# A change to a kernel

A Trainium2 kernel in raw Bass. Each change is traced through the code before it is run; then its result is given, and at the end why.

## The inputs

From the reference program:

~~~python
D_MODEL = 1024
BATCH = 1
SEQ = 256
DEPTH = 4
N_MIXERS = 3
EPS = 1e-6
SB_HEAD_DIM = 64
SB_HEADS = D_MODEL // SB_HEAD_DIM
Q_BLOCK = 128
CHUNK = 128
SG_WIDTH = D_MODEL
SG_GROUPS = 8
SG_HEAD_DIM = SG_WIDTH // SG_GROUPS
SSM_GROUP = 16
SSM_GROUPS = D_MODEL // SSM_GROUP
SSM_STATE = 64
DT_MIN = 1e-3
DT_MAX = 1e-1
D_FF = 2816
CONV_K = 3
N_A = (DEPTH + 2) // 3
N_B = (DEPTH + 1) // 3
N_C = DEPTH // 3
DEPTH_2 = 1
HEAD_DIM = 64
ROPE_DIM = HEAD_DIM // 4
ROPE_THETA = 500000.0
NORM_EPS = 1e-6
ATTN_SCALE = HEAD_DIM ** -0.5
NSA_HEADS = 8
NSA_GROUPS = 2
NSA_REP = NSA_HEADS // NSA_GROUPS
CMP_LEN = 32
CMP_STRIDE = 16
CMP_HIDDEN = 256
SEL_BLOCK = 64
SEL_TOPN = 8
WINDOW = 512
WIN_QBLOCK = 128
NSA_QCHUNK = 64
MOBA_HEADS = 8
MOBA_BLOCK = 256
MOBA_TOPK = 3
MOBA_QCHUNK = 16
PAD_MULT = 256
D_FF_2 = ((-(-8 * D_MODEL // 3)) + 255) // 256 * 256
PLE_DIM = 256
IN_COLS = sum(IN_SPLITS)
IN_CUTS = tuple(int(c) for c in np.cumsum(IN_SPLITS)[:-1])
def setup_inputs(seed=0):
    out = dict(first_inputs(seed))
    for name, value in second_inputs(seed + 1).items():
        if name != "x":
            out[name + "_2"] = value
    return out
def setup_inputs(seed=0):
    import zlib
    import numpy as np
    out = dict(_drawn_inputs(seed))
    spreads = {}
    factors = {'sg_norm_g': 2.926,
     'ssm_lam_re': 8.0,
     'ssm_log_dt': 2.749,
     'ssm_b_re': 3.601,
     'ssm_b_im': 3.583,
     'ssm_c_re': 3.63,
     'ssm_c_im': 3.501,
     'ffn_conv_b': 4.392,
     'nsa_q_gain_2': 6.33,
     'nsa_kc_gain_2': 8.0,
     'nsa_ks_gain_2': 8.0,
     'nsa_kw_gain_2': 8.0,
     'nsa_pe_k_2': 8.0,
     'nsa_pe_v_2': 3.957,
     'moba_q_gain_2': 6.347,
     'moba_k_gain_2': 7.138,
     'g_ple_2': 3.645}
    for name, (base, spread) in spreads.items():
        noise = np.random.default_rng([zlib.crc32(name.encode()), seed]).standard_normal(out[name].shape)
        drawn = base * np.exp(spread * noise) if base else spread * noise
        out[name] = __import__('jax').numpy.asarray(drawn.astype(out[name].dtype))
    for name, factor in factors.items():
        out[name] = (out[name] * factor).astype(out[name].dtype)
    return out
~~~

## The kernel

This version passes the check below. Parts that the changes do not touch are left out, as marked.

~~~python
from contextlib import ExitStack
import numpy as np
import concourse.bass as bass
from concourse import mybir
ALU = mybir.AluOpType
ACT_F = mybir.ActivationFunctionType
AX = mybir.AxisListType
F32 = mybir.dt.float32
F32R = mybir.dt.float32r
I32 = mybir.dt.int32
P = 128
T = 256
D = 1024
KT = D // P
DFF = 2816
NB = DFF // 256
# ... lines 17 to 59 left out
    def up(self, name, *key, by=1):
        of = SEMAPHORE.get(name, name)
        n = self.count.get(of, 0) + by
        self.count[of] = n
        assert self.value.get((name, key), n if self.final else None) == (n if self.final else None), (name, key)
        self.value[name, key] = n
        return self.handle.get(of), by
    def on(self, name, *key):
        return SEMAPHORE.get(name, name), self.value[name, key] if self.final else 0
# ... lines 69 to 71 left out
    def then_inc(self, sem, by):
        return self
# ... lines 74 to 77 left out
    def wait_ge(self, name, value):
        if self.e is not None and self.seen.get(name, 0) < value:
            self.seen[name] = value
            self.e.wait_ge(self.sig.handle[name], value)
    def matmul(self, *a, **k):
        return NOP if self.e is None else self.e.matmul(*a, **k)
    def transpose(self, *a, **k):
        return NOP if self.e is None else self.e.transpose(*a, **k)
    def activation(self, *a, **k):
        return NOP if self.e is None else self.e.activation(*a, **k)
    def preload_act_table_set(self, *a, **k):
        return NOP if self.e is None else self.e.preload_act_table_set(*a, **k)
    def tensor_tensor(self, *a, **k):
        return NOP if self.e is None else self.e.tensor_tensor(*a, **k)
# ... lines 92 to 101 left out
    def tensor_copy(self, *a, **k):
        return NOP if self.e is None else self.e.tensor_copy(*a, **k)
# ... lines 104 to 125 left out
def weight_plan(A):
# ... lines 127 to 140 left out
    def ffn(l):
        up, dn = (A["ffn_w_up"][l], A["ffn_w_down"][l]) if l < 4 else (A["w_ffn_in_2"][0], A["w_ffn_out_2"][0])
        for blk in range(NB + 2):
            if blk < NB:
                for s in range(2):
                    tile(("up", l, s, blk), rows(up, 0, 8, s * DFF + blk * 256, s * DFF + (blk + 1) * 256), 8, 256)
# ... lines 147 to 182 left out
    stick("stick0", 0), ffn(0), gating(), ffn(1), s5(), ffn(2), stick("stick1", 1), ffn(3), second(), ffn(4), ple()
# ... lines 184 to 186 left out
class Net:
    def __init__(self, nc, A, out, stack):
        self.nc, self.A, self.out = nc, A, out
        self.sig = Signals()
        self.up, self.on = self.sig.up, self.sig.on
        def sb(name, shape, dt=F32):
            return stack.enter_context(nc.sbuf_tensor(name, shape, dt))
        self.raw = [sb(f"raw{i}", [P, 2048]) for i in range(NRAW)]
# ... lines 195 to 202 stand in the diff
        self.ar2 = sb("arena2", [P, 9216])
        self.ident = sb("ident", [P, P])
        self.ntri = sb("ntri", [P, P])
        self.nones = sb("nones", [P, P])
        self.gt = sb("gt", [P, 112])
        self.cv = sb("cv", [P, 704])
        self.sm = sb("sm", [P, 640])
        self.p2 = sb("p2", [P, 512])
# ... lines 211 to 217 stand in the diff
        self.index = {key: i for i, (key, _, _, _) in enumerate(self.plan)}
        self.jk = carve(self.ar, 8192, 2, D)
        self.cst = carve(self.ar2, 8192, 7, P)
        self.wsS = carve(self.ar2, 7168, 8, P)
# ... lines 222 to 230 left out
    def loads(self, sp):
        for i, (key, src, k, n) in enumerate(self.plan):
            if i >= NRAW:
                sp.wait_ge(*self.on("lo", i - NRAW))
            dst = self.raw[i % NRAW][:, 0:k * n].rearrange("p (k n) -> p k n", k=k)
# ... lines 236 to 238 left out
            else:
                sp.dma_start(dst, src).then_inc(*self.up(f"raw{i % NRAW}", i, by=16))
            if key == ("gv", 1, 1):
                self.bias_rows(sp)
    def cut_hi(self, ac, key, ahead=NHL - 1):
        last = min(self.index[key] + ahead, len(self.plan) - 1)
        while self.hi_done <= last:
            i = self.hi_done
            _, _, k, n = self.plan[i]
            if i == 0:
                ac.wait_ge(*self.on("raw_first"))
                ac.activation(self.whi[0][:, 0:1024], self.raw[0][:, 0:1024], ACT_F.Copy).then_inc(*self.up("hi_first"))
                ac.wait_ge(*self.on("raw0", 0))
                ac.activation(self.whi[0][:, 1024:2048], self.raw[0][:, 1024:2048], ACT_F.Copy).then_inc(*self.up("hi", 0))
                self.hi_done = 1
                continue
            ac.wait_ge(*self.on(f"raw{i % NRAW}", i))
            if i >= NHL:
                ac.wait_ge(*self.on("tile", *self.plan[i - NHL][0]))
            ac.activation(self.whi[i % NHL][:, 0:k * n], self.raw[i % NRAW][:, 0:k * n], ACT_F.Copy).then_inc(*self.up("hi", i))
            self.hi_done += 1
    def cut_lo(self, dv, key, ahead=NHL - 1):
        last = min(self.index[key] + ahead, len(self.plan) - 1)
        while self.lo_done <= last:
            i = self.lo_done
            _, _, k, n = self.plan[i]
            s = slice(0, k * n)
            if i == 0:
                dv.wait_ge(*self.on("hi_first"))
                dv.tensor_tensor(self.wlo[0][:, 0:1024], self.raw[0][:, 0:1024], self.whi[0][:, 0:1024].bitcast(F32),
                                 ALU.subtract).then_inc(*self.up("lo_first"))
                s = slice(1024, 2048)
            dv.wait_ge(*self.on("hi", i))
            dv.tensor_tensor(self.wlo[i % NHL][:, s], self.raw[i % NRAW][:, s], self.whi[i % NHL][:, s].bitcast(F32),
                             ALU.subtract).then_inc(*self.up("lo", i))
# ... lines 274 to 286 left out
    def feat_major(self, pe, w, m, nk, o, ah, al, k0=0, ol_of=None):
        for k in range(nk):
            if ol_of is not None:
                pe.wait_ge(*self.on("ol", ol_of, k0 + k))
# ... lines 291 to 300 stand in the diff
            for m in range(2):
                o, c = bank[:, m * 256:(m + 1) * 256], slice(m * P, (m + 1) * P)
                pe.matmul(o, w[0][:, k, c], self.xh[:, k, :], start=k == m == 0, stop=False, skip_group_check=True)
                pe.matmul(o, w[0][:, k, c], self.xl[:, k, :], start=False, stop=False, skip_group_check=True)
                ins = pe.matmul(o, w[1][:, k, c], self.xh[:, k, :], start=False, stop=k == KT - 1, skip_group_check=True)
        return ins
    def tok_major(self, pe, w, nk, k0, nK, ah, al, outs, n, xl_of=None):
        for k in range(nk):
            if xl_of is not None:
                pe.wait_ge(*self.on("xl", xl_of, max(k0 + k, 1)))
            for t in range(2):
                for j in range(len(outs[t])):
                    ts = slice(t * P, (t + 1) * P)
# ... lines 314 to 316 left out
    def into_residual(self, pe, w, k0, key, st, first, final):
        outs = [[self.B[4 + 2 * t + j][:, :] for j in range(2)] for t in range(2)]
        hi, lo = (self.xh, self.xl) if st == "second" else (self.oh, self.ol)
# ... lines 320 to 322 left out
        if final and st in self.RAW_AFTER:
            nxt = self.RAW_AFTER[st]
            for t, j in ((0, 0), (1, 0), (0, 1), (1, 1)):
                if t == j == 1:
                    pe.wait_ge(*self.on("x_new", nxt, 1, 0))
                    for tt in range(2):
                        self.raw_turn_pe(pe, nxt, tt, 0)
                part(0, t, j)
                ins = part(1, t, j)
                if (t, j) != (1, 1):
                    ins.then_inc(*self.up("sum", st, t, j))
            ins.then_inc(*self.up("tile", *key))
            return
        if final:
            for t in range(2):
                for j in range(2):
                    part(0, t, j)
                    ins = part(1, t, j)
                    if (t, j) != (1, 1):
                        ins.then_inc(*self.up("sum", st, t, j))
# ... lines 343 to 349 left out
    def add_residual(self, dv, st, nxt, key):
        if nxt in self.RAW:
            for t, j in ((0, 0), (1, 0), (0, 1), (1, 1)):
# ... lines 353 to 355 left out
                dv.wait_ge(*(self.on("tile", *key) if t == j == 1 else self.on("sum", st, t, j)))
# ... lines 357 to 359 left out
        for t in range(2):
            for j in range(2):
# ... lines 362 to 369 left out
                else:
                    dv.wait_ge(*self.on("sum", st, t, j))
# ... lines 372 to 381 left out
    def out_proj_pe(self, pe, st, i, more=()):
# ... lines 383 to 386 left out
        for k in (i,) if st == "second" else (2 * i, 2 * i + 1):
            pe.wait_ge(*self.on("ol", st, k))
        self.into_residual(pe, w, 2 * i, ("proj", st, i), st, i == 0, i == 3)
    def setup_pool(self, po):
# ... lines 391 to 394 left out
        po.memset(self.nones[:, :], -1.0).then_inc(*self.up("const", "nones"))
        po.wait_ge(*self.on("const", "nones"))
# ... lines 397 to 415 left out
    RAW = {"ffn2": 40, "ffn3": 56, "ffn4": 72}
# ... lines 417 to 419 left out
    def raw_turn_pe(self, pe, st, t, j):
        pe.wait_ge(*self.on("x_new", st, t, j))
        for kt in range(4 * j, 4 * j + 4):
            b, c = self.raw_at(st, kt)
            ins = pe.transpose(b[:, c + t * P:c + (t + 1) * P], self.x[:, t, kt * P:(kt + 1) * P], self.ident[:, :])
            if t:
                ins.then_inc(*self.up("x_turned", st, kt))
    def raw_high_act(self, ac, st, j):
        for kt in range(4 * j, 4 * j + 4):
            b, c = self.raw_at(st, kt)
            ac.wait_ge(*self.on("x_turned", st, kt | 1))
            ac.activation(self.xh[:, kt, :], b[:, c:c + 256], ACT_F.Copy, scale=self.gcol(self.RAW[st] + kt)).then_inc(*self.up("xh", st, kt))
    def raw_low_dve(self, dv, st, j):
        for kt in range(4 * j, 4 * j + 4):
            b, c = self.raw_at(st, kt)
            dv.wait_ge(*self.on("xh", st, kt | 1))
            dv.scalar_tensor_tensor(self.xl[:, kt, :], b[:, c:c + 256], self.gcol(self.RAW[st] + kt), self.xh[:, kt, :].bitcast(F32),
                                    ALU.mult, ALU.subtract).then_inc(*self.up("xl", st, kt))
    def raw_act(self, ac, st):
        ss = self.small("ss" + st, 5)
        ac.wait_ge(*self.on("gains2" if self.RAW[st] >= 64 else "gains"))
        def squares(t, j):
            c = slice(j * 512, (j + 1) * 512)
# ... lines 443 to 455 left out
    def raw_diag_dve(self, dv, st):
        rs, dg = self.small("rs" + st, 6), self.diag(st)
        for t in range(2):
            dv.wait_ge(*self.on("rstd", st, t))
            dv.tensor_scalar(dg[:, t, :], self.ident[:, :], rs[:, t:t + 1], -32.0, ALU.mult, ALU.mult).then_inc(*self.up("scaled", st, t))
# ... lines 461 to 467 stand in the diff
    NORM_BANKS = {"stick0": (4, 5, 0, 1, 2, 3, 6, 7), "stick1": (4, 5, 0, 1, 2, 3, 6, 7), "s5": (4, 5, 0, 1, 2, 3, 6, 7),
                  "ffn2": (0, 1, 4, 5, 6, 7, 2, 3), "ple": (4, 5, 6, 7)}
    def norm_banks(self, st):
        return self.NORM_BANKS.get(st, (0, 1, 2, 3, 4, 5, 6, 7))
    def turned_at(self, st, kt):
        banks = self.norm_banks(st)
        n = KT // len(banks)
# ... lines 475 to 479 left out
    def diag(self, st):
        return carve(self.ar, 2048, 2, P) if st == "second" else carve(self.ar, 8192, 2, P)
    def wait_x(self, e, st, t, j, half=False):
        if st == "stick0":
            e.wait_ge(*self.on(f"x_in{t}{j}"))
        elif half:
# ... lines 486 to 488 left out
    def norm_act(self, ac, st, gcol, more=None):
# ... lines 490 to 492 left out
        for t in range(2):
            for j in range(2):
                last = t == j == 1
                c = slice(j * 512, 768 if last else (j + 1) * 512)
# ... lines 497 to 505 left out
    def turned_act(self, ac, st, gcol):
# ... lines 507 to 510 left out
        for kt in range(KT):
            b, c = self.turned_at(st, kt)
            ac.wait_ge(*self.on("x_turned", st, kt // n))
            ac.activation(self.xh[:, kt, :], b[:, c:c + 256], ACT_F.Copy, scale=self.gcol(gcol + kt)).then_inc(*self.up("xh", st, kt))
# ... lines 515 to 541 left out
    def turned_dve(self, dv, st, gcol):
        n = KT // len(self.norm_banks(st))
        for kt in range(KT):
            b, c = self.turned_at(st, kt)
            dv.wait_ge(*self.on("xh", st, n * (kt // n) + n - 1))
            dv.scalar_tensor_tensor(self.xl[:, kt, :], b[:, c:c + 256], self.gcol(gcol + kt), self.xh[:, kt, :].bitcast(F32),
                                    ALU.mult, ALU.subtract).then_inc(*self.up("xl", st, kt))
    def norm_pe(self, pe, st):
# ... lines 550 to 554 left out
        for t in range(2):
            pe.wait_ge(*self.on("scaled", st, t))
            for kt in range(KT):
# ... lines 558 to 573 left out
    def up_scaled(self):
        return carve(self.ar, 4096, 4, 256)
    def up_bank(self, blk, s):
        return self.B[2 * (blk % 2) + s][:, :].rearrange("p (a b) -> p a b", b=256)
    def ffn_pe(self, pe, l, hook=None):
        st = f"ffn{l}"
        raw = st in self.RAW
        for blk in range(NB + 2):
# ... lines 582 to 591 stand in the diff
                        pe.wait_ge(*self.on("prep_out", l, PREP_BANKS[l, blk]))
                    if l == 1 and blk >= 6:
# ... lines 594 to 600 stand in the diff
                            ins = self.feat_major(pe, w, m, 8, self.up_bank(blk, s)[:, m, :], self.xh, self.xl)
                    ins.then_inc(*self.up("tile", "up", l, s, blk))
                    if hook and l == 1 and s == 0:
                        hook(blk)
            if raw and blk == 0:
                self.raw_scale_pe(pe, st)
            if hook and (l != 1 or blk >= NB):
                hook(blk)
            if blk >= 2:
# ... lines 610 to 616 stand in the diff
            if blk < NB:
                self.cut_hi(ac, ("up", l, 0, blk))
            if 1 <= blk <= NB:
                b, i = blk - 1, (blk - 1) % 3
                if l < 4:
                    gin = self.conv_buf(b)[:, 2:4, :]
                    ac.wait_ge(*self.on("up_out", l, b, 1))
                else:
                    gin = self.up_scaled()[:, 0:2, :]
                    ac.wait_ge(*self.on("up_scaled", l, b, 0))
                if b >= 2:
                    ac.wait_ge(*self.on("gated", l, b - 2))
                ac.activation(self.gate_buf(b), gin, ACT_F.Silu).then_inc(*self.up("silu", l, b))
                ac.wait_ge(*self.on("gated", l, b))
                if b >= 3:
                    ac.wait_ge(*self.on("tile", "dn", l, b - 3))
# ... lines 633 to 641 stand in the diff
                c = self.conv_buf(blk)
                if blk >= 2:
# ... lines 644 to 655 stand in the diff
        st = f"ffn{l}"
        raw = st in self.RAW
        for blk in range(NB + 2):
            if raw and blk == 0:
# ... lines 660 to 663 left out
            if blk < NB:
                self.cut_lo(dv, ("up", l, 0, blk))
            if 1 <= blk <= NB:
# ... lines 667 to 669 left out
                else:
                    ain = self.up_scaled()[:, 2:4, :]
                    dv.wait_ge(*self.on("up_scaled", l, b, 1))
                dv.wait_ge(*self.on("silu", l, b))
                p = self.prod_buf(b)
                dv.tensor_tensor(p, ain, self.gate_buf(b), ALU.mult).then_inc(*self.up("gated", l, b))
                dv.wait_ge(*self.on("oh_ffn", l, b))
                dv.tensor_tensor(self.ol[:, 2 * i:2 * i + 2, :], p, self.oh[:, 2 * i:2 * i + 2, :].bitcast(F32),
                                 ALU.subtract).then_inc(*self.up("ol_ffn", l, b))
# ... lines 679 to 691 stand in the diff
                c = self.conv_buf(blk)
                for sh in (1, 2):
                    for s in range(2):
                        up = self.up_scaled()[:, 2 * s:2 * s + 2, :] if raw else self.up_bank(blk, s)
                        dv.wait_ge(*(self.on("tap2", l, blk, s) if sh == 1 else self.on("tap1", l, blk, s)))
# ... lines 697 to 700 left out
                        ins.then_inc(*self.up("tap1" if sh == 1 else "up_out", l, blk, s))
            if blk >= 2:
                self.cut_lo(dv, ("dn", l, blk - 2), 2 if blk < NB + 1 else 1)
        self.add_residual(dv, st, nxt, ("dn", l, NB - 1))
# ... lines 705 to 717 left out
    def stick_pe(self, pe, st, early=None):
        qT, kT, v, (m_, _, w_) = self.stick_bufs()
        B = self.B
# ... lines 721 to 742 left out
        def scores(p):
# ... lines 744 to 750 left out
            for h in pair:
                pe.matmul(self.stick_z(h)[:, 256:384], kT[rows_of(h), p, P:T], qT[rows_of(h), p, P:T], start=False, stop=True,
                          skip_group_check=True).then_inc(*self.up("scores", st, h))
        def sums(h):
# ... lines 755 to 758 left out
            pe.matmul(z[:, 256:384], self.ntri[:, :], m[:, 256:384], start=False, stop=True,
                      skip_group_check=True).then_inc(*self.up("sums", st, h))
        def values(p):
# ... lines 762 to 768 left out
            elif 1 <= p < 5:
                pe.wait_ge(*self.on("ol", st, p - 1))
# ... lines 771 to 802 left out
    def stick_act(self, ac, st, early=None):
        qT, kT, v, (_, ln_, w_) = self.stick_bufs()
        B = self.B
        def qk(s, c):
# ... lines 807 to 809 left out
            if c == 0:
                ac.activation(qT[:, 2 * s:2 * s + 2, :], bv, ACT_F.Copy, scale=0.125).then_inc(*self.up("qk_out", st, s, c))
            else:
                ac.activation(kT[:, 2 * s:2 * s + 2, :], bv, ACT_F.Copy).then_inc(*self.up("qk_out", st, s, c))
        def fill(what, *key):
# ... lines 815 to 818 left out
            else:
                blk, s = key
                self.cut_hi(ac, ("v", st, blk, s))
                if s == 1:
                    ac.wait_ge(*self.on("tile", "v", st, blk, 1))
                    ac.activation(v[:, 0, blk * 512:(blk + 1) * 512], B[6][:, :], ACT_F.Copy).then_inc(*self.up("v_act", st, blk))
        def high(p):
            ac.wait_ge(*self.on("values", st, p))
            ac.activation(self.oh[:, p, :], self.stick_out(p)[:, 0:256], ACT_F.Copy).then_inc(*self.up("oh", st, p))
# ... lines 828 to 853 left out
    def stick_dve(self, dv, st, nxt, early=None):
        qT, kT, v, (m_, ln_, _) = self.stick_bufs()
        B = self.B
        def low(p):
            dv.wait_ge(*self.on("oh", st, p))
            dv.tensor_tensor(self.ol[:, p, :], self.stick_out(p)[:, 0:256], self.oh[:, p, :].bitcast(F32), ALU.subtract).then_inc(*self.up("ol", st, p))
# ... lines 860 to 897 left out
    def stick_pool(self, po, st, early=None):
        _, _, _, (m_, _, w_) = self.stick_bufs()
        def diag(v3):
            d = v3.rearrange("p (a b) -> p a b", b=P)[:, 0:3:2, :]
            return po.affine_select(out=d, in_=d, compare_op=ALU.is_gt, fill=0.0, base=0, pattern=[[0, 2], [1, P]], channel_multiplier=-1)
        for n in range(9):
            if n:
                for h in (2 * n - 2, 2 * n - 1):
                    po.wait_ge(*self.on("w_exp", st, h))
                    diag(w_[h % 4]).then_inc(*self.up("w_masked", st, h))
            if n < 8:
                for h in (2 * n, 2 * n + 1):
                    po.wait_ge(*self.on("m_sum", st, h))
                    diag(m_[h % 4]).then_inc(*self.up("m_masked", st, h))
# ... lines 912 to 935 left out
        B, cst = self.B, self.cst
# ... lines 937 to 958 left out
        B = self.B
# ... lines 960 to 982 left out
    def gating_pe(self, pe):
        _, vg, _, _, _ = self.gating_bufs()
        B = self.B
        for blk in range(2):
# ... lines 987 to 991 left out
        def spatial(g):
# ... lines 993 to 998 left out
            pe.matmul(b[:, P:T], vg[:, 1, g * P:(g + 1) * P], self.wsT[:, g, :], start=True, stop=True).then_inc(*self.up("spatial", g))
# ... lines 1000 to 1015 left out
        B, ss = self.B, self.small("ssg", 2)
        for blk in range(2):
# ... lines 1018 to 1049 left out
        for blk in range(2):
# ... lines 1051 to 1071 left out
            dv.tensor_tensor(self.ol[:, g, :], gbuf, self.oh[:, g, :].bitcast(F32), ALU.subtract).then_inc(*self.up("ol", "gate", g))
# ... lines 1073 to 1177 left out
        T, (m1, m2) = b["T"], b["tm"]
# ... lines 1179 to 1352 left out
                dv.tensor_copy(self.ar2[:, 4608:4704], self.B[0][:, 0:96]).then_inc(*self.up("prep_out", 0, 1))
# ... lines 1354 to 1395 left out
                    ins = dv.tensor_tensor(b["KT"][:, :, 3 - i, :].rearrange("p j (g h) -> p j g h", g=2),
                                           bv[:, :, i, :].unsqueeze(2).to_broadcast([P, 8, 2, 16]),
                                           par.unsqueeze(1).unsqueeze(3).to_broadcast([P, 8, 2, 16]), ALU.mult)
# ... lines 1399 to 1401 left out
                dv.tensor_tensor(b["KT"][:, :, 0, :], b["KT"][:, :, 0, :], b["DE"], ALU.add).then_inc(*self.up("s5_kd"))
# ... lines 1403 to 1425 left out
    def s5_pe(self, pe):
        U4, _, R = self.s5_bufs()
        B = self.B
# ... lines 1429 to 1470 left out
        def glu(hf, c, s):
# ... lines 1472 to 1478 left out
            pe.wait_ge(*self.on("ol", "s5", 2 * s + 1))
# ... lines 1480 to 1535 left out
    def s5_magnitudes(self, ac, j):
# ... lines 1537 to 1541 left out
        ac.activation(mg[:, :, :, 0], par6[:, 0:1].unsqueeze(2).to_broadcast([P, 4, 2]), ACT_F.Copy, scale=0.0).then_inc(*self.up("s5_mag", j))
# ... lines 1543 to 1560 left out
    def s5_act(self, ac):
        _, yT, R = self.s5_bufs()
        B = self.B
        def gelu(n):
            ac.wait_ge(*self.on("y", 2 * n + 1))
            if n:
                ac.wait_ge(*self.on("ol", "s5", n - 1))
            ac.activation(yT, B[2 + n % 2][:, :].rearrange("p (a b) -> p a b", b=256), ACT_F.Gelu_apprx_tanh).then_inc(*self.up("y_gelu", n))
            ac.wait_ge(*self.on("y_gelu", n))
            ac.activation(self.oh[:, 2 * n:2 * n + 2, :], yT, ACT_F.Copy).then_inc(*self.up("oh", "s5", n))
# ... lines 1571 to 1623 left out
    def s5_pool(self, po):
        U4, _, R = self.s5_bufs()
        par, _, _ = self.s5_masks()
        for j in range(4):
# ... lines 1628 to 1631 left out
            po.tensor_tensor(R["um"][j % 2].rearrange("p g q c -> p g (q c)"),
                             U4[:, j, :, :].rearrange("p q c -> p (q c)").unsqueeze(1).to_broadcast([P, 2, 256]),
                             par.unsqueeze(2).to_broadcast([P, 2, 256]), ALU.mult).then_inc(*self.up("u_masked", j))
    def s5_dve(self, dv, nxt):
        U4, yT, R = self.s5_bufs()
        mag4, B = self.s5_views()["mag4"], self.B
# ... lines 1638 to 1648 left out
        def turned(n):
# ... lines 1650 to 1654 left out
            dv.tensor_tensor(z[:, :, 1, :], t1[:, :, 1, :], t2[:, :, 0, :], ALU.subtract).then_inc(*self.up("z_in", n))
# ... lines 1656 to 1660 left out
        def turn_out(n):
# ... lines 1662 to 1667 left out
            dv.tensor_tensor(R["cz"][n % 2], z, tab[:, :, 0:1, :].to_broadcast([P, 4, 2, 64]), ALU.mult).then_inc(*self.up("cz", n))
        def low(n):
            dv.wait_ge(*self.on("oh", "s5", n))
            dv.tensor_tensor(self.ol[:, 2 * n:2 * n + 2, :], yT, self.oh[:, 2 * n:2 * n + 2, :].bitcast(F32),
                             ALU.subtract).then_inc(*self.up("ol", "s5", n))
# ... lines 1673 to 1719 left out
    def nsa_views(self):
        a2 = self.ar2
        v = {"CM": carve(a2, 5632, 3, P), "CM2": carve(a2, 6016, 2, 16), "GG": carve(a2, 6048, 6, 64), "ROT": carve(a2, 6432, 2, 2, 8),
             "ROTC": carve(a2, 6464, 2, 8), "REP": carve(a2, 6480, 8, 16), "BDM": carve(a2, 6608, 8), "DUP": carve(a2, 6624, 2, P),
             "PE_T": carve(a2, 6880, 2, 16), "W2": carve(a2, 6912, 2, 2, 64), "PST": carve(a2, 7168, 2, P), "BD": carve(a2, 7424, 8, 64),
             "KC": carve(a2, 7936, 2, 64), "VC": carve(a2, 8064, 2, 64), "KCT": carve(a2, 5376, 32), "HID": carve(a2, 8208, 2, 2, 30),
             "SCR": carve(a2, 8336, 256), "PS": carve(a2, 8600, 2, 256), "FG": carve(self.ar, 6144, D), "FG2": carve(self.ar, 7168, D)}
        for name, n in (("iv", 8), ("an", 24), ("sn", 24), ("cs", 24), ("rt", 24), ("pf", 3)):
            v[name] = self.small(name, n)
        v["pi"] = self.small("pi", 3).bitcast(I32)
        return v
    def nsa_prep_pool(self, po):
# ... lines 1732 to 1745 left out
        diag = CM[:, 0:3:2, :]
        po.affine_select(out=diag, in_=diag, compare_op=ALU.is_ge, fill=NEG, base=0, pattern=[[0, 2], [-1, P]], channel_multiplier=1)
# ... lines 1748 to 1765 left out
        po.dma_start(v["PS"], A["p_2"].rearrange("a b (t p) d -> p (a b t) d", p=P)).then_inc(*self.up("p_in", by=16))
# ... lines 1767 to 1770 left out
        po.dma_start(v["pi"][0:15, 2:3], pos[:, 31:T:16].rearrange("b c -> c b"), allow_slow_non_contiguous=True).then_inc(*self.up("pos_in1", by=16))
        po.wait_ge(*self.on("fg_in"))
        po.tensor_tensor(v["FG2"], v["FG"], v["FG"], ALU.mult).then_inc(*self.up("fg2", "square"))
        po.wait_ge(*self.on("fg2", "square"))
        po.tensor_scalar(v["FG2"], v["FG2"], EPS, None, ALU.add).then_inc(*self.up("fg2"))
# ... lines 1776 to 1785 stand in the diff
    def nsa_prep_act(self, ac):
        v = self.nsa_views()
        def at(blk):
            if blk == 8:
                ac.wait_ge(*self.on("nsa_angle"))
                ac.activation(v["sn"], v["an"], ACT_F.Sin).then_inc(*self.up("nsa_sin"))
                ac.activation(v["rt"], v["an"], ACT_F.Abs).then_inc(*self.up("nsa_abs"))
                ac.wait_ge(*self.on("nsa_abs"))
                ac.activation(v["cs"], v["rt"], ACT_F.Sin, scale=-1.0, bias=self.hpi[:, 0:1]).then_inc(*self.up("nsa_cos"))
        return at
# ... lines 1796 to 1804 stand in the diff
                an, t1 = v["an"], v["rt"]
                dv.wait_ge(*self.on("pos_in1"))
                dv.tensor_copy(v["pf"], v["pi"]).then_inc(*self.up("nsa_pos"))
                dv.wait_ge(*self.on("nsa_pos"))
# ... lines 1809 to 1815 left out
                dv.tensor_scalar(t1, t1, MAGIC, None, ALU.subtract).then_inc(*self.up("nsa_turn", 2))
# ... lines 1817 to 1834 left out
        st, v = "second", self.nsa_views()
# ... lines 1836 to 1894 left out
        st = self.small("cmp_st", 48)
# ... lines 1896 to 1898 left out
    def second_pe(self, pe):
        N, V, B = self.nsa_views(), self.mix_views(), self.B
        QK, QT, VV = V["QK"], V["QT"], V["VV"]
        def block(name):
            bk = self.BLOCK_BANKS[name]
            for s in range(2):
# ... lines 1905 to 1910 left out
                self.tok_major(pe, w, 4, 4 * s, 8, self.xh, self.xl, [[B[bk[t]][:, :]] for t in range(2)], 512).then_inc(*self.up("tile", name, s))
# ... lines 1912 to 1950 left out
    Y_TURN = {0: (0, 1), 1: (1, 2), 2: (4, 7), 3: (6, 7)}
# ... lines 1952 to 1954 left out
    def merge_pe(self, pe, w, i, s):
        b = self.B[self.MERGE_BANK[i, s]]
        for n, k in enumerate((0, 1, 2, 3) if i % 2 == 0 else (0, 2, 1, 3)):
            pe.wait_ge(*self.on("ol", "y", 2 + k // 2 if i % 2 == 0 else k % 2))
# ... lines 1959 to 1965 left out
    def y_turn_pe(self, pe, V, p):
        src, bank = V["OA"].rearrange("p t h d -> p t (h d)"), self.B[self.Y_TURN[p][1]]
# ... lines 1968 to 1971 left out
    def y_turn_act(self, ac, p):
        ac.wait_ge(*self.on("y_turned", p))
        ac.activation(self.oh[:, self.y_tiles(p), :], self.B[self.Y_TURN[p][1]][:, :].rearrange("p (a b) -> p a b", b=256),
                      ACT_F.Copy).then_inc(*self.up("oh", "y", p))
    def y_turn_dve(self, dv, p):
        dv.wait_ge(*self.on("oh", "y", p))
        dv.tensor_tensor(self.ol[:, self.y_tiles(p), :], self.B[self.Y_TURN[p][1]][:, :].rearrange("p (a b) -> p a b", b=256),
                         self.oh[:, self.y_tiles(p), :].bitcast(F32), ALU.subtract).then_inc(*self.up("ol", "y", p))
# ... lines 1980 to 1982 left out
    def attend_pe(self, pe, N, V):
        B, QT, VV, side = self.B, V["QT"], V["VV"], self.B[7]
        def fronts(n):
# ... lines 1986 to 1995 left out
            for u in (n, n + 1):
                qi, ki, base, _, _, _ = self.UNITS[u]
                r = slice(64 * base, 64 * base + 64)
                pe.matmul(B[u % 2][:, P:384], QT[r, qi, P:T], QT[r, ki, :], start=False, stop=True, skip_group_check=True).then_inc(
# ... lines 2000 to 2053 left out
        def c_values(t):
            pe.wait_ge(*(self.on("cmp_out", 0) if t else self.on("ol", "y", 3)))
# ... lines 2056 to 2078 left out
        for n in range(28):
# ... lines 2080 to 2118 left out
            if n in self.Y_SIDE:
                p = self.Y_SIDE[n]
                pe.wait_ge(*self.on("a_norm", {2: 3, 3: 7, 0: 19}[p]))
                pe.wait_ge(*{2: self.on("c_pc"), 3: self.on("ol", "y", 2), 0: self.on("cmp_out", 1)}[p])
# ... lines 2123 to 2129 left out
    def second_act(self, ac):
        N, V, B = self.nsa_views(), self.mix_views(), self.B
# ... lines 2132 to 2186 left out
    def heads_turn_act(self, ac, V, p):
        ac.wait_ge(*self.on("qt_turned", p))
        ac.activation(V["QT"][:, 2 * p:2 * p + 2, :], self.B[self.QT_OUT[p][1]][:, :].rearrange("p (a b) -> p a b", b=256),
                      ACT_F.Copy).then_inc(*self.up("qt_act", p))
    def attend_act(self, ac, N, V):
# ... lines 2192 to 2196 left out
        for n in range(28):
# ... lines 2198 to 2205 left out
            if n == self.C_PC + 1:
                ac.wait_ge(*self.on("c_turned"))
                ac.activation(V["PC"], side[:, 0:256].rearrange("p (a b) -> p a b", b=P), ACT_F.Copy).then_inc(*self.up("c_pc"))
# ... lines 2209 to 2223 left out
            if n == self.C_SCORES + 1:
                ac.wait_ge(*self.on("sc_top"))
                ac.activation(V["sc16"], V["sc16"], ACT_F.Exp, scale=SCALE).then_inc(*self.up("sc_exp"))
            if 4 < n < 20 and n % 2:
# ... lines 2228 to 2230 left out
                ac.activation(V["GZ"][i // 4][i % 4], self.B[6][:, :].rearrange("p (a b) -> p a b", b=256),
                              ACT_F.Copy).then_inc(*self.up("gz_out", i))
                self.cut_hi(ac, ("gz", i + 1) if i < 7 else ("mup", 0))
            if 2 <= n < 26 and n % 2:
# ... lines 2235 to 2238 left out
                ac.activation(V["PTB"][h % 3], self.B[2 + h % 2][:, 0:384], ACT_F.Copy).then_inc(*self.up("a_pt_act", h))
# ... lines 2240 to 2265 left out
    def second_pool(self, po):
        N, V = self.nsa_views(), self.mix_views()
# ... lines 2268 to 2285 left out
    def second_dve(self, dv, nxt):
        N, V, B = self.nsa_views(), self.mix_views(), self.B
# ... lines 2288 to 2321 left out
        KT2, PE_T = V["KT2"], N["PE_T"]
# ... lines 2323 to 2336 left out
        dv.tensor_tensor(V["fl"][:, 0:960], self.ar2[:, 4608:5568], V["fh"][:, 0:960].bitcast(F32), ALU.subtract).then_inc(*self.up("fl_cut"))
# ... lines 2338 to 2355 left out
        for i in (1, 3):
# ... lines 2357 to 2364 left out
            for s2 in (i - 1, i):
                dv.wait_ge(*self.on("oh", "second", s2))
                dv.tensor_tensor(self.xl[:, 2 * s2:2 * s2 + 2, :], V["GZ"][0][s2], self.xh[:, 2 * s2:2 * s2 + 2, :].bitcast(F32),
                                 ALU.subtract).then_inc(*self.up("ol", "second", s2))
# ... lines 2369 to 2382 left out
    def attend_dve(self, dv, N, V):
        B, side, OA = self.B, self.B[7], V["OA"]
# ... lines 2385 to 2392 left out
        for n in range(29):
# ... lines 2394 to 2438 left out
            if n - 1 == self.C_SCORES:
# ... lines 2440 to 2446 left out
                dv.tensor_tensor(sc16, sc16, mx.unsqueeze(2).to_broadcast([P, 16, 16]), ALU.subtract).then_inc(*self.up("sc_top"))
            if n == self.C_PROB:
# ... lines 2449 to 2454 left out
                dv.tensor_tensor(sc16, sc16, rcp.unsqueeze(2).to_broadcast([P, 16, 16]), ALU.mult).then_inc(*self.up("c_prob"))
# ... lines 2456 to 2478 left out
            if n >= 5:
# ... lines 2480 to 2486 left out
                for i in range(2):
                    o, ps = OA[:, i, oi, :], B[4 + h % 2][:, 64 * i:64 * i + 64]
                    if gk == 2:
                        ins = dv.scalar_tensor_tensor(o, ps, sv[:, 4 + i:5 + i], o, ALU.mult, ALU.add)
                    else:
                        ins = dv.tensor_scalar(o, ps, sv[:, 4 + i:5 + i], None, ALU.mult)
# ... lines 2493 to 2502 left out
            if n == 26:
                self.gate_dve(dv, V, 2, 0)
        self.y_turn_dve(dv, 1)
        self.gate_dve(dv, V, 2, 1)
# ... lines 2507 to 2516 stand in the diff
                        ins = pe.transpose(b[:, kk * 256 + t * P:kk * 256 + (t + 1) * P], ps[:, t, kk * P:(kk + 1) * P], self.ident[:, :])
                ins.then_inc(*self.up("p_turned"))
# ... lines 2519 to 2534 stand in the diff
        w = self.tile(pe, "pp")
        outs = [[B[2 * t + j][:, :] for j in range(2)] for t in range(2)]
        self.tok_major(pe, w, 2, 0, 2, self.oh[:, 6:8, :], self.ol[:, 6:8, :], outs, 512).then_inc(*self.up("tile", "pp"))
        self.norm_pe(pe, "ple")
        for c in range(4):
            w = self.tile(pe, "pg", c)
            for t in range(2):
                for k in range(8):
                    pe.wait_ge(*self.on("xl", "ple", max(k, 1)))
                    ins = self.mm3(pe, B[4 + c][:, t * 256:(t + 1) * 256], self.xh[:, k, t * P:(t + 1) * P], self.xl[:, k, t * P:(t + 1) * P],
                                   w[0][:, k, :], w[1][:, k, :], k == 0, k == 7)
            ins.then_inc(*self.up("tile", "pg", c))
    def ple_act(self, ac):
        pj, sg = self.ple_bufs()
        B = self.B
# ... lines 2550 to 2552 left out
        for t in range(2):
            for j in range(2):
                ac.activation(pj[:, t, j * 512:(j + 1) * 512], B[2 * t + j][:, :], ACT_F.Copy).then_inc(*self.up("pj", t, j))
# ... lines 2556 to 2657 left out
    def tensor(self, pe):
# ... lines 2659 to 2670 left out
        self.norm_pe(pe, "stick1")
        self.stick_pe(pe, "stick1")
        self.ffn_pe(pe, 3, self.nsa_prep_pe(pe))
        self.norm_pe(pe, "second")
# ... lines 2675 to 2681 stand in the diff
        sig = net.sig
        for run in (net.sync, net.gpsimd, net.scalar, net.vector, net.tensor):
            run(Eng(None, sig))
        sig.settle({name: stack.enter_context(nc.semaphore(name)) for name in sorted(sig.count)})
        block = stack.enter_context(nc.Block())
# ... lines 2687 to 2698 left out
def kernel(**inputs):
# ... lines 2700 to 2709 left out
    out = nc.dram_tensor("out_0", (1, T, D), F32, kind="ExternalOutput").ap()
# ... lines 2711 to 2713 left out
~~~

## The check

Each version is built for the chip and then run in the instruction-level simulator with its race detector on. The run must end, and the outputs must be finite and agree with the reference within bounds. A version can fail by a data race, a semaphore race, a deadlock, NaN or inf, wrong values, a read of memory that it has not written, or a refusal by the build. The simulator fills memory that was never written with NaN and refuses most reads of bytes that still belong to an earlier tile.

## Change 1, to the kernel above

~~~diff
--- before.py
+++ after.py
@@ -195,8 +195,8 @@
         self.whi = [sb(f"whi{i}", [P, 2048], F32R) for i in range(NHL)]
         self.wlo = [sb(f"wlo{i}", [P, 2048], F32R) for i in range(NHL)]
         self.x = sb("xres", [P, 2, D])
-        self.xh = sb("xh", [P, KT, T], F32R)
-        self.xl = sb("xl", [P, KT, T], F32R)
+        self.xhl = sb("xhl", [P, KT, 2 * T], F32R)
+        self.xh, self.xl = self.xhl[:, :, 0:T], self.xhl[:, :, T:2 * T]
         self.oh = sb("oh", [P, KT, T], F32R)
         self.ol = sb("ol", [P, KT, T], F32R)
         self.ar = sb("arena", [P, 10240])
@@ -211,7 +211,8 @@
         self.em = sb("em", [P, 512])
         self.hpi = sb("hpi", [P, 1])
         self.mhalf = sb("mhalf", [P, 64])
-        self.B = [stack.enter_context(nc.psum_tensor(f"ps{i}", [P, 512], F32)) for i in range(8)]
+        self.ps = stack.enter_context(nc.psum_tensor("ps", [P, 8, 512], F32))
+        self.B = [self.ps[:, i, :] for i in range(8)]
         self.s5w = nc.dram_tensor("s5w", [8, P, 1024], F32, kind="Internal").ap()
         self.smalls, self.sm_used = {}, 0
         self.plan = weight_plan(A)
@@ -291,10 +292,18 @@
             ins = self.mm3(pe, o, w[0][:, k, m * P:(m + 1) * P], w[1][:, k, m * P:(m + 1) * P], ah[:, k0 + k, :], al[:, k0 + k, :],
                            k == 0, k == nk - 1)
         return ins
+    def feat_wide(self, pe, w, s, st=None):
+        for k, m in [(k, m) for k in range(KT) for m in range(2)] if st else [(k, m) for m in range(2) for k in range(KT)]:
+            if st and m == 0:
+                if k == 2:
+                    self.raw_turn_pe(pe, st, 1, 1)
+                pe.wait_ge(*self.on("xl", st, k))
+            bank, c = self.B[2 * s + m], slice(m * P, (m + 1) * P)
+            pe.matmul(bank[:, :], w[0][:, k, c], self.xhl[:, k, :], start=k == 0, stop=False, skip_group_check=True)
+            ins = pe.matmul(bank[:, 0:256], w[1][:, k, c], self.xh[:, k, :], start=False, stop=k == KT - 1, skip_group_check=True)
+        return ins
     def feat_major_pair(self, pe, w, bank, st):
         for k in range(KT):
-            if st in self.RAW and k == 2:
-                self.raw_turn_pe(pe, st, 1, 1)
             pe.wait_ge(*self.on("xl", st, k))
             if st == "stick0" and k == 4:
                 pe.wait_ge(*self.on("lo", 0))
@@ -461,7 +470,7 @@
     def raw_scale_pe(self, pe, st):
         for t in range(2):
             pe.wait_ge(*self.on("scaled", st, t))
-            ins = pe.matmul(self.B[3][:, t * P:(t + 1) * P], self.nones[:, :], self.diag(st)[:, t, :], start=True, stop=True)
+            ins = pe.matmul(self.B[4][:, t * P:(t + 1) * P], self.nones[:, :], self.diag(st)[:, t, :], start=True, stop=True)
         ins.then_inc(*self.up("r_turned", st))
     def raw_scale(self):
         return self.ar[:, 5120:5376]
@@ -582,10 +591,8 @@
             if blk < NB:
                 for s in range(2):
                     w = self.tile(pe, "up", l, s, blk)
-                    if raw and blk == s == 1:
-                        pe.wait_ge(*self.on("r_out", st))
-                    if raw and blk >= 2:
-                        pe.wait_ge(*self.on("up_scaled", l, blk - 2, s))
+                    if raw and blk >= 1:
+                        pe.wait_ge(*self.on("up_sum", l, blk - 1, s))
                     elif blk >= 2:
                         pe.wait_ge(*self.on("up_out" if l < 4 else ("silu", "gated")[s], l, blk - 2, *((s,) if l < 4 else ())))
                     if hook and (l, blk) in PREP_BANKS:
@@ -594,7 +601,9 @@
                         pe.wait_ge(*self.on("s5_in", blk - 6))
                     if raw and blk == s == 0:
                         self.raw_turn_pe(pe, st, 0, 1)
-                    if blk == s == 0:
+                    if raw:
+                        ins = self.feat_wide(pe, w, s, st if blk == s == 0 else None)
+                    elif blk == s == 0:
                         ins = self.feat_major_pair(pe, w, self.B[0], st)
                     else:
                         for m in range(2):
@@ -610,7 +619,16 @@
                 b = blk - 2
                 w = self.tile(pe, "dn", l, b)
                 pe.wait_ge(*self.on("ol_ffn", l, b))
+                if raw and b == 0:
+                    pe.wait_ge(*self.on("r_out", st))
+                    if hook:
+                        pe.wait_ge(*self.on("prep_out", l, 1))
                 self.into_residual(pe, w, 2 * (b % 3), ("dn", l, b), st, b == 0, b == NB - 1)
+    def up_low_act(self, ac, l, blk, s):
+        ac.wait_ge(*self.on("tile", "up", l, s, blk))
+        if blk:
+            ac.wait_ge(*(self.on("up_out", l, blk - 1, s) if l < 4 else self.on(("silu", "gated")[s], l, blk - 1)))
+        ac.activation(self.up_scaled()[:, 2 * s:2 * s + 2, :], self.ps[:, 2 * s:2 * s + 2, 256:512], ACT_F.Copy).then_inc(*self.up("up_low", l, blk, s))
     def ffn_act(self, ac, l, hook=None):
         raw = f"ffn{l}" in self.RAW
         for blk in range(NB + 2):
@@ -633,9 +651,12 @@
                 ac.activation(self.oh[:, 2 * i:2 * i + 2, :], self.prod_buf(b), ACT_F.Copy).then_inc(*self.up("oh_ffn", l, b))
             if blk < NB:
                 self.cut_hi(ac, ("up", l, 1, blk))
+            if raw and blk < NB:
+                self.up_low_act(ac, l, blk, 0)
             if raw and blk == 0:
+                self.up_low_act(ac, l, 0, 1)
                 ac.wait_ge(*self.on("r_turned", f"ffn{l}"))
-                ac.activation(self.raw_scale(), self.B[3][:, 0:256], ACT_F.Copy).then_inc(*self.up("r_out", f"ffn{l}"))
+                ac.activation(self.raw_scale(), self.B[4][:, 0:256], ACT_F.Copy).then_inc(*self.up("r_out", f"ffn{l}"))
             if hook:
                 hook(blk)
             if blk < NB and l < 4:
@@ -644,12 +665,16 @@
                     ac.wait_ge(*self.on("gated", l, blk - 2))
                 ac.wait_ge(*self.on("conv_in", 1))
                 for s in range(2):
+                    if raw and blk and s:
+                        self.up_low_act(ac, l, blk, 1)
                     ac.wait_ge(*(self.on("up_scaled", l, blk, s) if raw else self.on("tile", "up", l, s, blk)))
                     up = self.up_scaled()[:, 2 * s:2 * s + 2, :] if raw else self.up_bank(blk, s)
                     for m in range(2):
                         ins = ac.activation(c[:, 2 * s + m, :], up[:, m, :], ACT_F.Identity,
                                             scale=self.conv_col(l, blk, 2, s, m), bias=self.conv_col(l, blk, 3, s, m))
                     ins.then_inc(*self.up("tap2", l, blk, s))
+            elif 0 < blk < NB:
+                self.up_low_act(ac, l, blk, 1)
             if blk >= 2:
                 self.cut_hi(ac, ("dn", l, blk - 2))
     def ffn_dve(self, dv, l, nxt, hook=None):
@@ -679,13 +704,16 @@
             if blk < NB:
                 self.cut_lo(dv, ("up", l, 1, blk))
             if raw and blk < NB:
-                for s in range(2):
-                    dv.wait_ge(*self.on("tile", "up", l, s, blk))
-                    dv.wait_ge(*self.on("r_out", st))
-                    if blk:
-                        dv.wait_ge(*(self.on("tap2", l, blk - 1, s) if l < 4 else self.on(("silu", "gated")[s], l, blk - 1)))
-                    dv.tensor_tensor(self.up_scaled()[:, 2 * s:2 * s + 2, :], self.up_bank(blk, s),
-                                     self.raw_scale().unsqueeze(1).to_broadcast([P, 2, 256]), ALU.mult).then_inc(*self.up("up_scaled", l, blk, s))
+                for what, s in (("sum", 0), ("sum", 1), ("scale", 0), ("scale", 1)) if blk == 0 else (("sum", 0), ("scale", 0), ("sum", 1), ("scale", 1)):
+                    u, halves = self.up_scaled()[:, 2 * s:2 * s + 2, :], self.ps[:, 2 * s:2 * s + 2, :]
+                    if what == "sum":
+                        dv.wait_ge(*self.on("up_low", l, blk, s))
+                        dv.tensor_tensor(u, halves[:, :, 0:256], u, ALU.add).then_inc(*self.up("up_sum", l, blk, s))
+                    else:
+                        dv.wait_ge(*self.on("up_sum", l, blk, s))
+                        dv.wait_ge(*self.on("r_out", st))
+                        dv.tensor_tensor(u, u, self.raw_scale().unsqueeze(1).to_broadcast([P, 2, 256]),
+                                         ALU.mult).then_inc(*self.up("up_scaled", l, blk, s))
             if hook:
                 hook(blk)
             if blk < NB and l < 4:
@@ -1776,10 +1804,9 @@
     def nsa_prep_pe(self, pe):
         v = self.nsa_views()
         def at(blk):
-            if blk == 4:
-                pe.wait_ge(*self.on("up_out", 3, 3, 0))
+            if blk == 1:
                 pe.wait_ge(*self.on("pe_in1"))
-                b = self.B[2]
+                b = self.B[7]
                 pe.transpose(b[:, 0:16], v["PST"][0:16, 0, :], self.ident[0:16, 0:16])
                 pe.transpose(b[:, 16:32], v["PST"][0:16, 1, :], self.ident[0:16, 0:16]).then_inc(*self.up("pe_turned"))
         return at
@@ -1796,9 +1823,9 @@
     def nsa_prep_dve(self, dv):
         v = self.nsa_views()
         def at(blk):
-            if blk == 4:
+            if blk == 1:
                 dv.wait_ge(*self.on("pe_turned"))
-                dv.tensor_copy(v["PE_T"], self.B[2][:, 0:32].rearrange("p (a b) -> p a b", b=16)).then_inc(*self.up("prep_out", 3, 4))
+                dv.tensor_copy(v["PE_T"], self.B[7][:, 0:32].rearrange("p (a b) -> p a b", b=16)).then_inc(*self.up("prep_out", 3, 1))
             if blk == 5:
                 dv.memset(v["pi"], 0).then_inc(*self.up("pos_zero"))
             if blk == 7:
@@ -2507,10 +2534,9 @@
     def ple_bufs(self):
         return carve(self.ar, 512, 2, D), carve(self.ar, 2560, 2, D)
     def p_turn_pe(self, pe):
-        ps, b = self.nsa_views()["PS"], self.B[2]
+        ps, b = self.nsa_views()["PS"], self.B[7]
         def at(blk):
-            if blk == 2:
-                pe.wait_ge(*self.on("up_scaled", 4, 1, 0))
+            if blk == 1:
                 pe.wait_ge(*self.on("p_in"))
                 for kk in range(2):
                     for t in range(2):
@@ -2519,16 +2545,16 @@
         return at
     def p_turn_act(self, ac):
         def at(blk):
-            if blk == 2:
+            if blk == 1:
                 ac.wait_ge(*self.on("p_turned"))
-                ac.activation(self.oh[:, 6:8, :], self.B[2][:, :].rearrange("p (a b) -> p a b", b=256), ACT_F.Copy).then_inc(*self.up("oh", "p"))
+                ac.activation(self.oh[:, 6:8, :], self.B[7][:, :].rearrange("p (a b) -> p a b", b=256), ACT_F.Copy).then_inc(*self.up("oh", "p"))
         return at
     def p_turn_dve(self, dv):
         def at(blk):
-            if blk == 2:
+            if blk == 1:
                 dv.wait_ge(*self.on("oh", "p"))
-                dv.tensor_tensor(self.ol[:, 6:8, :], self.B[2][:, :].rearrange("p (a b) -> p a b", b=256), self.oh[:, 6:8, :].bitcast(F32),
-                                 ALU.subtract).then_inc(*self.up("prep_out", 4, 2))
+                dv.tensor_tensor(self.ol[:, 6:8, :], self.B[7][:, :].rearrange("p (a b) -> p a b", b=256), self.oh[:, 6:8, :].bitcast(F32),
+                                 ALU.subtract).then_inc(*self.up("prep_out", 4, 1))
         return at
     def ple_pe(self, pe):
         B = self.B
@@ -2675,7 +2701,7 @@
         self.second_pe(pe)
         self.ffn_pe(pe, 4, self.p_turn_pe(pe))
         self.ple_pe(pe)
-PREP_BANKS = {(0, 2): 1, (3, 5): 4, (4, 3): 2, **{(1, b + 1): b for b in range(1, 5)}}
+PREP_BANKS = {(0, 2): 1, **{(1, b + 1): b for b in range(1, 5)}}
 def program(nc, A, out):
     with ExitStack() as stack:
         net = Net(nc, A, out, stack)
~~~

### Trace

1. The diff, hunk by hunk.
- `xh`, `xl` become slices of one `xhl` [P, 8, 512].
- PSUM becomes one tensor `ps` [P, 8, 512]; `B[i]` is a slice.
- `feat_wide` is added; the turn at k == 2 leaves `feat_major_pair`.
- The `raw_scale_pe` output moves from B[3] to B[4].
- `ffn_pe` for raw layers waits `up_sum(blk-1, s)` and calls `feat_wide`.
- Block 0 of the down projection waits `r_out` and `prep_out(l, 1)`; `up_low_act` is added.
- `ffn_act` calls `up_low_act` in three places and reads B[4].
- `ffn_dve` splits into "sum" and "scale", signalling `up_sum` and `up_scaled`.
- The ffn3 and ffn4 hooks move to block 1 and B[7]; `PREP_BANKS` loses two entries.

2. Shapes. `xhl` takes 8*512*4 = 16 KiB per partition, exactly the two old tensors. `ps` takes 8*2 KiB, all of PSUM, as the eight tensors did. `B[i]` is one 2 KiB bank, and slicing a slice gives the same column ranges. Printed uses such as `self.xh[:, kt, :]` remain legal with row step 512. Views of `xh` or `B` in left-out lines cannot be checked.

3. Are the products right? The wide matmul puts wh·xh in columns 0:256 and wh·xl in 256:512; the second adds wl·xh to 0:256. Adding the halves gives the former three products. The output is 512 fp32, one bank, and the moving operand is 512 wide, which the Trainium skill gives as the maximum. `start=k == 0` on the wide matmul clears the whole bank once; the second matmul never starts, so it adds. Columns 256:512 never receive stop; the skill's PSUM page says the last flag has no observable effect, and `skip_group_check=True` is set.

4. Is completion signalled for both banks? For later blocks the order is m = 0 with k 0..7, then m = 1. The increment of "tile" sits on the last matmul. The skill states that matmuls complete in program order, so bank 2s is finished too.

5. Banks by block. s = 0 uses banks 0 and 1, s = 1 uses 2 and 3, in every block. PE at block 1, s = 0 waits `up_sum(l, 0, 0)`. That DVE add waits `up_low(l, 0, 0)`, so both the ACT read of 256:512 and the DVE read of 0:256 precede the overwrite. Blocks 5 and 10 follow the same chain. ACT and DVE never read one bank together, because the add waits on the copy. While ACT reads banks 0 and 1, PE writes 2 and 3.

6. Are the new operands legal? The ACT copy reads [P, 2, 256] from PSUM to SBUF. The DVE add has one PSUM input and one SBUF input, below the limit of one PSUM tensor. The scale is all SBUF; it waits `up_sum` first, so the same-engine read after write has its semaphore.

7. Reuse of `up_scaled`. For l < 4, `up_low_act` at blk waits `up_out(blk-1, s)`. That final DVE tap follows "tap1", which follows "tap2" on ACT, so all readers are done. For l = 4, s = 0 waits `silu(blk-1)`, the reader of slots 0:2, and s = 1 waits `gated(blk-1)`, the reader of 2:4. At block 0 the first writer is now ACT, after `tile up`; PE reached that only after all `xl`.

8. Could block 0 lock? ACT does low(0), low(1), then waits `r_turned`. PE does up 0, up 1, then `raw_scale_pe`. DVE orders sum 0, sum 1, scale 0, scale 1; the sums need no `r_out`. PE block 1 needs only the sums. No cycle appears.

9. Could block 1 lock in ffn3? ACT issues low(1, 0), then its hook, then waits `up_scaled(1, 0)`, then low(1, 1). DVE does sum 0, scale 0 before sum 1, so `up_scaled(1, 0)` needs no low(1, 1). PE's s = 1 matmuls wait `up_sum(0, 1)`, already given in block 0. Their weights are cut by DVE before the sums. The DVE hook waits `pe_turned`, which PE issues after s = 1 with no need of the taps.

10. And in ffn4? ACT's hook waits `p_turned` before low(1, 1). PE issues that transpose after both s of block 1, without `up_sum(1, 1)`. Then `elif 0 < blk < NB` issues low(1, 1), DVE adds, and its own hook waits `oh p`. The `elif` is reached only for l = 4, where no conv exists. Blocks 1 to 10 each get low(s = 1) once; block 0 got it beside the scale. `up_low` is therefore raised 22 times in each raw layer.

11. Who frees B[4] and B[7]? The residual banks are read by DVE before `x_new`, and PE has waited `x_new(1, 1)` in `raw_turn_pe(pe, st, 1, 1)`. The next writers are the down projection at blk 2, which waits `r_out` for B[4] and `prep_out(l, 1)` for B[7]. The latter is raised in both moved DVE hooks, `prep_out(3, 1)` and `(4, 1)`; the removed table entries guarded only the old B[2].

12. Data of the moved hooks. `pe_in1` and `p_in` are still waited, and `PST`, `PS` come from DMAs on the Pool queue. `oh[:, 6:8]` is outside the slots 0:6 that i = b % 3 uses. Whether Pool's issue of `pe_in1` depends on a later ffn3 event is in left-out lines.

13. `feat_wide` in block 0 writes B[1] from k = 0, where the pair version wrote only B[0] at that stage. Could `raw_at` place turned x in B[1]? The k == 2 turn and the readers for kt 4..7 come after that write. The lines of `raw_at` are left out. PE waits `x_new(nxt, 1, 0)` before turning j = 0, which suggests freed residual banks, but the bank for j = 1 is not shown. Banks 2 and 3 would be safe, since s = 1 runs after every `xl`; a printed conflict cannot be established.

14. Turn calls: (0, 1) stays before the first tile and (1, 1) is made once, inside `feat_wide` under `st and m == 0` at k == 2. For non-raw layers the pair code keeps its waits. Nothing is doubled or lost.

15. Weighing. No printed line yields a race, a cycle or a wrong sum. The riskiest new access is the early write of B[1]; its place depends on `raw_at`, unseen. The riskiest printed one is the overwrite of banks 0 to 3 each block, closed by `self.on("up_sum", l, blk - 1, s)`. The forecast is that the version passes; a clash of B[1] with turned x would show as wrong values or a race.

Verdict before the run: it passes the check (chance of passing: 77 in 100).

### Result

The version passed the check. It also gave the right result on a Trainium2 chip.

## Why change 1 passed

A near version deadlocked:

~~~text
DeadlockException: Deadlock detected!
simulate(): machine quiescent with 62 timeline(s) still parked — deadlock:
  core 0 I-1053: parked on SemWait { wait: SyncWait { sync_type: semaphore, id: 142, ant_name: Some("norm_dve"), wait_mode: sem_ge_imm, wait_value: Some(30), wait_reg: None }, receive_overhead_ns: 35 }
  core 0 I-12234: parked on SemWait { wait: SyncWait { sync_type: semaphore, id: 209, ant_name: Some("up_sum"), wait_mode: sem_ge_imm, wait_value: Some(2), wait_reg: None }, receive_overhead_ns: 29 }
[cut]
~~~

From that version to this one:

~~~diff
--- before.py
+++ after.py
@@ -652,5 +652,8 @@
             if blk < NB:
                 self.cut_hi(ac, ("up", l, 1, blk))
+            if raw and blk < NB:
+                self.up_low_act(ac, l, blk, 0)
             if raw and blk == 0:
+                self.up_low_act(ac, l, 0, 1)
                 ac.wait_ge(*self.on("r_turned", f"ffn{l}"))
                 ac.activation(self.raw_scale(), self.B[4][:, 0:256], ACT_F.Copy).then_inc(*self.up("r_out", f"ffn{l}"))
@@ -663,6 +666,6 @@
                 ac.wait_ge(*self.on("conv_in", 1))
                 for s in range(2):
-                    if raw:
-                        self.up_low_act(ac, l, blk, s)
+                    if raw and blk and s:
+                        self.up_low_act(ac, l, blk, 1)
                     ac.wait_ge(*(self.on("up_scaled", l, blk, s) if raw else self.on("tile", "up", l, s, blk)))
                     up = self.up_scaled()[:, 2 * s:2 * s + 2, :] if raw else self.up_bank(blk, s)
@@ -671,7 +674,6 @@
                                             scale=self.conv_col(l, blk, 2, s, m), bias=self.conv_col(l, blk, 3, s, m))
                     ins.then_inc(*self.up("tap2", l, blk, s))
-            elif blk < NB:
-                for s in range(2):
-                    self.up_low_act(ac, l, blk, s)
+            elif 0 < blk < NB:
+                self.up_low_act(ac, l, blk, 1)
             if blk >= 2:
                 self.cut_hi(ac, ("dn", l, blk - 2))
~~~

The place most likely to break was the ACT and DVE exchange in block 0 of a raw layer. DVE there runs `(("sum", 0), ("sum", 1), ("scale", 0), ("scale", 1))`, so `up_scaled` for s = 0 comes after the sum for s = 1, which waits `up_low` for s = 1. ACT must therefore issue both copies before it waits for any `up_scaled`. In this version `self.up_low_act(ac, l, blk, 0)` and `self.up_low_act(ac, l, 0, 1)` stand before the conv loop.

The near version, for l < 4, issued `self.up_low_act(ac, l, blk, s)` inside that loop. ACT copied s = 0, then waited `up_scaled` for s = 0; DVE waited `up_low` for s = 1, which ACT had not issued: a cycle. The message fits: `up_sum` never reaches 2, and I-12234 is likely PE's wait in block 1 of ffn2, `self.on("up_sum", l, blk - 1, s)` with s = 1. The printed code does not place the `norm_dve` line; the other 60 timelines are cut, so the ACT and DVE waits of the cycle are read from the code, not from the message. From block 1 the order is sum, scale, sum, scale, which suits the loop. The rule comes from the code: queue order against waits. The chip run is given as correct for this version; no chip run of the near version is shown.

The trace in hindsight. Step 8 decided it: "ACT does low(0), low(1), then waits `r_turned`", with DVE's two sums free of `r_out`; that is the cycle of the near version, closed here. Steps 9 and 10 close the later blocks.

Step 1 is false where it says `up_low_act` is called "in three places": `ffn_act` has four calls, for (blk, 0), (0, 1), (blk, 1) in the conv loop, and (blk, 1) in the `elif`. The count of 22 in step 10 holds, since NB = 11. Step 6 is also wrong to put the DVE add "below the limit of one PSUM tensor": its one PSUM input is exactly at that limit, which is allowed.

Steps 2, 12 and 13 left doubts on unprinted lines: views of `xh` and `B`, Pool's `pe_in1`, and `raw_at`. The pass shows no fault from them in this run.

To carry over. When one engine's two-way step is split into stages, list both engines' instruction order for the first trip separately, and check that each stage's input is issued before its producer waits on a later stage's result.
